# A change to a kernel

A Trainium2 kernel in raw Bass. Each change is traced through the code before it is run; then its result is given, and at the end why.

## The inputs

From the reference program:

~~~python
D_MODEL = 1024
BATCH = 1
SEQ = 1024
DEPTH = 1
DEC_BATCH = 8
DEC_SEQ = 1
PAST_LEN = 8192
PAGE_SIZE = 128
N_META = 16
RMS_EPS = 1e-6
MLA_HEADS = 16
Q_LORA = 384
KV_LORA = 256
NOPE_DIM = 64
ROPE_DIM = 32
V_DIM = D_MODEL // MLA_HEADS
ROPE_THETA = 10000.0
Q_BLOCK = 128
MLA_SCALE = (NOPE_DIM + ROPE_DIM) ** -0.5
NEG_BIG = -1e30
GDN_HEADS = 8
GDN_DK = 128
GDN_DV = D_MODEL // GDN_HEADS
GDN_KEY = GDN_HEADS * GDN_DK
GDN_VAL = GDN_HEADS * GDN_DV
GDN_QKV = 2 * GDN_KEY + GDN_VAL
CONV_W = 4
CHUNK = 64
N_GROUPS = 4
EXPERTS_PER_GROUP = 8
N_EXPERTS = N_GROUPS * EXPERTS_PER_GROUP
TOP_K = 2
D_EXPERT = 256
MOE_BLOCK = 128
OFF_KV = Q_LORA
OFF_QKV = OFF_KV + KV_LORA + ROPE_DIM
OFF_Z = OFF_QKV + GDN_QKV
OFF_B = OFF_Z + GDN_VAL
OFF_A = OFF_B + GDN_HEADS
OFF_GM = OFF_A + GDN_HEADS
OFF_GG = OFF_GM + D_MODEL
D_IN = OFF_GG + D_MODEL
IN_SPLITS = [OFF_KV, OFF_QKV, OFF_Z, OFF_B, OFF_A, OFF_GM, OFF_GG]
kernel_name = 'hybrid_mla_gdn_hmoe_step'
~~~

The reference program's inputs, by name, type and shape:

~~~text
x_prompt: float32 [1, 1024, 1024]
x_sample: float32 [8, 1, 1024]
cache_kv_latent: float32 [1, 640, 128, 256]
cache_k_rope: float32 [1, 640, 128, 32]
page_table: int32 [8, 64]
state_conv: float32 [1, 8, 3, 3072]
state_gdn: float32 [1, 8, 8, 128, 128]
meta_tokens: float32 [16, 1024]
norm_mix: float32 [1, 1024]
w_in: float32 [1, 1024, 6832]
q_norm: float32 [1, 384]
w_uq: float32 [1, 384, 16, 96]
kv_norm: float32 [1, 256]
w_uk: float32 [1, 256, 16, 64]
w_uv: float32 [1, 256, 16, 64]
conv_w: float32 [1, 4, 3072]
a_log: float32 [1, 8]
dt_bias: float32 [1, 8]
gdn_norm: float32 [1, 128]
w_out: float32 [1, 1024, 1024]
norm_ffn: float32 [1, 1024]
w_group: float32 [1, 1024, 4]
b_group: float32 [1, 4]
w_router: float32 [1, 1024, 32]
b_router: float32 [1, 32]
w_gate: float32 [1, 32, 1024, 256]
w_up: float32 [1, 32, 1024, 256]
w_down: float32 [1, 32, 256, 1024]
norm_final: float32 [1024]
~~~

## The kernel

This version passes the check below. Parts that the changes do not touch are left out, as marked.

~~~python
from contextlib import ExitStack
import concourse.bass as bass
from concourse import mybir
F32 = mybir.dt.float32
I32 = mybir.dt.int32
F32R = mybir.dt.float32r
BF16 = mybir.dt.bfloat16
ALU = mybir.AluOpType
ACT = mybir.ActivationFunctionType
AX_X = mybir.AxisListType.X
P = 128
D = 1024
KD = D // P
NS = 8
META = 16
SEQ = 1024
PROMPT = META + SEQ
ROWS = NS + PROMPT
HEAD_ROWS = NS + META
NT = 1 + SEQ // P
TILES = [(0, HEAD_ROWS)] + [(HEAD_ROWS + P * i, P) for i in range(NT - 1)]
CHUNKS = [(NS, META)] + TILES[1:]
EPS = 1e-6
HEADS = 16
QL = 384
KQ = QL // P
CL = 256
NOPE = 64
ROPE = 32
HALF = ROPE // 2
QK = NOPE + ROPE
# ... lines 32 to 44 left out
EXPERTS = GROUPS * PER_GROUP
DE = 256
BLOCKS = (2 * ROWS + EXPERTS * (P - 1) + P - 1) // P
SLOTS = BLOCKS * P
BANK = 512
# ... lines 50 to 64 left out
    def sb(self, name, shape, dt=F32):
        return self.stack.enter_context(self.nc.sbuf_tensor(name, shape, dt))
    def ps(self, name, shape):
        return self.stack.enter_context(self.nc.psum_tensor(name, shape, F32))
    def sem(self, name):
        self.sems.append(self.nc.alloc_semaphore(name=name))
        return self.sems[-1]
# ... lines 72 to 77 left out
def chained(eng, sem):
    count = [0]
    def link(ins):
        count[0] += 1
        ins.then_inc(sem, 1)
        eng.wait_ge(sem, count[0])
# ... lines 84 to 88 left out
        last = nc.tensor.matmul(out, lhs[a], rhs[b], start=(start and i == 0), stop=(stop and i == 2))
    return last
def load_constants(k):
# ... lines 92 to 98 left out
    with k.scope() as s:
        rows = s.sb("vec_rows", [P, P])
# ... lines 101 to 103 left out
        with nc.Block() as block:
            @block.sync
            def _(sp):
# ... lines 107 to 109 left out
                sp.dma_start(rows[V_CONV:V_MIX, :], d["conv_w"].rearrange("a w (j p) -> (a w j) p", p=P)).then_inc(c_loaded, 16)
                sp.dma_start(rows[V_MIX:V_Q, :], d["norm_mix"].rearrange("a (j p) -> (a j) p", p=P)).then_inc(c_loaded, 16)
                sp.dma_start(rows[V_Q:V_GDN, :], d["q_norm"].rearrange("a (j p) -> (a j) p", p=P)).then_inc(c_loaded, 16)
                sp.dma_start(rows[V_GDN:V_GDN + 1, :], d["gdn_norm"]).then_inc(c_loaded, 16)
            @block.vector
            def _(dve):
# ... lines 116 to 118 left out
                nc.vector.memset(rows[:], 0.0).then_inc(c_zero, 1)
# ... lines 120 to 122 left out
            def _(pe):
                pe.wait_ge(c_loaded, 6 * 16)
                nc.tensor.transpose(turned[:], rows[:], k.ident[:]).then_inc(c_turned, 1)
def normalise_input(k):
    nc, d = k.nc, k.dram
    with k.scope() as s:
# ... lines 129 to 135 left out
        zeroed, masked, hi_kept, lo_made = (s.sem(f"na_{n}") for n in ("zeroed", "masked", "hi_kept", "lo_made"))
        squared, meaned, inverted, rooted, scaled, turn_done, kept = (s.sem(f"na_{n}") for n in (
            "squared", "meaned", "inverted", "rooted", "scaled", "turned", "kept"))
        with nc.Block() as block:
            @block.sync
            def _(sp):
                for t, (r0, n) in enumerate(TILES):
# ... lines 143 to 145 left out
                    if t == 0:
                        sp.dma_start(x[0:NS, 0, :], d["x_sample"].rearrange("b t d -> (b t) d")).then_inc(loaded[0], 16)
                        sp.dma_start(x[NS:HEAD_ROWS, 0, :], d["meta_tokens"]).then_inc(loaded[0], 16)
# ... lines 149 to 151 left out
            def _(pool):
                nc.gpsimd.memset(k.qd[:, 0, :], 0.0)
                nc.gpsimd.memset(k.kvd[:, 0, :], 0.0).then_inc(zeroed, 1)
            @block.scalar
            def _(act):
# ... lines 157 to 160 left out
                def keep_hi(t):
                    r0, n = TILES[t]
                    act.wait_ge(masked, t + 1)
                    nc.scalar.copy(k.hT_hi[:, :, r0:r0 + n], m[:, :, 0:n]).then_inc(hi_kept, 1)
# ... lines 165 to 175 left out
            def _(dve):
# ... lines 177 to 189 left out
                for t, (r0, n) in enumerate(TILES):
                    dve.wait_ge(squared, t + 1)
                    nc.vector.tensor_scalar(mean[0:n, t:t + 1], ss[0:n, t:t + 1], 1.0 / D, EPS,
                                            ALU.mult, ALU.add).then_inc(meaned, 1)
# ... lines 194 to 213 left out
def project_input(k):
    nc, d = k.nc, k.dram
    w_in = d["w_in"][0].rearrange("(c p) n -> p c n", p=P)
    projT = d["projT"].rearrange("(g c) p t -> g p c t", c=4)
    with k.scope() as s:
# ... lines 219 to 229 stand in the diff
                (OFF_BA, 2 * GH, [(r0, n, t) for t, (r0, n) in enumerate(CHUNKS)] + [(0, NS, NT)],
                 lambda n, t: k.ba[0:n, t, :])]
        token_units = sum(len(j[2]) for j in jobs)
        assert token_units % 2 == 0
        J = len(jobs)
        runs = [(OFF_QKV, 0, 2, ACT.Copy), (OFF_QKV + 2 * BANK, 2, 4, ACT.Copy), (OFF_QKV + 6 * BANK, 6, 2, ACT.Silu), (OFF_G, 8, 4, ACT.Sigmoid)]
        with nc.Block() as block:
            @block.sync
            def _(sp):
                def load(before, c0, n, first):
                    for x in range(4):
                        if not first or x >= 2:
                            sp.wait_ge(w_split, before * 4 + (x - 1))
                        sp.dma_start(piece[:, x % 2, :, 0:n], w_in[:, 2 * x:2 * x + 2, bass.ds(c0, n)]).then_inc(piece_loaded[x % 2], 16)
                for i, (c0, n, tiles, _) in enumerate(jobs):
                    load(i, c0, n, i == 0)
# ... lines 246 to 250 left out
            def _(pe):
# ... lines 252 to 262 left out
                for _, g0, ng, _ in runs:
                    with pe.Fori(0, ng // 2) as i:
                        for h in range(2):
                            slot = (J + h) % 2
# ... lines 267 to 276 left out
            def _(dve):
                def split_weights(slot, n, before):
                    for x in range(4):
# ... lines 280 to 286 left out
                        nc.vector.tensor_tensor(w_lo[:, slot, 2 * x:2 * x + 2, 0:n], mine, m[:, :, 0:n], ALU.subtract).then_inc(w_split, 1)
# ... lines 288 to 297 left out
            def _(act):
                unit = 0
                for i, (c0, n, tiles, to) in enumerate(jobs):
                    for r0, m, t in tiles:
                        act.wait_ge(acc_ready, unit + 1)
                        nc.scalar.activation(to(m, t), acc[0:m, unit % 2, 0, 0:n], ACT.Copy).then_inc(acc_kept, 1)
                        unit += 1
                for _, g0, ng, func in runs:
                    with act.Fori(0, ng // 2) as i:
                        for h in range(2):
                            if g0:
                                act.wait_ge(stored[h], i * 16 + 16 * (g0 // 2))
                            for c4 in range(4):
                                u = 4 * (g0 + h) + c4
                                act.wait_ge(acc_ready, i * 8 + (token_units + u + 1))
                                for b, (a0, a1) in enumerate(SPANS):
                                    last = nc.scalar.activation(out[:, h, c4, a0:a1], acc[:, u % 2, b, 0:a1 - a0], func)
# ... lines 315 to 323 stand in the diff
                            pool.wait_ge(acc_kept, i * 8 + (token_units + 4 * (g0 + h) + 4))
                            pool.dma_start(projT[bass.ds(i * 2 + (g0 + h), 1)].rearrange("g p c t -> p (g c) t"),
                                           out[:, h]).then_inc(stored[h], 16)
# ... lines 327 to 332 stand in the diff
        state_rows = s.sb("cv_state_rows", [3 * NS, 3 * D])
        stateT = s.sb("cv_stateT", [P, GC, 3 * NS])
        x = s.sb("cv_x", [P, 4, ROWS])
        y = s.sb("cv_y", [P, 4, ROWS])
        tail = s.sb("cv_tail", [NS, 3 * D])
        tail_p = s.sb("cv_tail_p", [3, 3 * D])
        norm = s.sb("cv_norm", [P, 4, ROWS])
        tail_ps = s.ps("cv_tail_ps", [NS, 2, BANK])
        sum_ps = s.ps("cv_sum_ps", [P, 2, 3, BANK])
# ... lines 342 to 354 left out
        with nc.Block() as block:
# ... lines 356 to 369 left out
            def _(dve):
# ... lines 371 to 380 left out
                for j in range(GC):
# ... lines 382 to 386 left out
                    for i in range(3):
# ... lines 388 to 391 left out
                        nc.vector.scalar_tensor_tensor(out=yj[:, 0:NS], in0=earlier(j, 2 - i), scalar=w(j, 2 - i),
                                                       in1=yj[:, 0:NS], op0=ALU.mult, op1=ALU.add).then_inc(
# ... lines 394 to 421 left out
            def _(pe):
# ... lines 423 to 438 left out
                for j in range(GC):
# ... lines 440 to 443 left out
                    nc.tensor.transpose(tail_ps[0:3, j % 2, P:2 * P], x[:, j % 4, ROWS - 3:], k.ident[:]).then_inc(tail_turned, 1)
                    if j in BATCH:
                        sums(BATCH[j])
def gdn_gates(k):
    nc, d = k.nc, k.dram
    NB = NT + 1
    with k.scope() as s:
# ... lines 451 to 456 left out
        loaded, step, acted = s.sem("gg_loaded"), s.sem("gg_step"), s.sem("gg_acted")
        sums = s.sem("gg_sums")
        sums_kept, diffed = s.sem("gg_sums_kept"), s.sem("gg_diffed")
        with nc.Block() as block:
# ... lines 461 to 494 left out
            def _(pe):
# ... lines 496 to 499 left out
                nc.tensor.matmul(t_ps[:, 0, :], k.ones[0:META, :], k.g[0:META, 0, :], start=True, stop=True).then_inc(sums, 1)
def gdn_prompt(k):
    nc, d = k.nc, k.dram
    with k.scope() as s:
        levels = s.sb("gp_levels", [P, 7, P])
        S = s.sb("gp_state", [P, GH, DK])
# ... lines 506 to 509 left out
        consts, zeroed = s.sem("gp_consts"), s.sem("gp_zeroed")
# ... lines 511 to 527 left out
        with nc.Block() as block:
# ... lines 529 to 541 left out
            def _(pe):
# ... lines 543 to 547 left out
                for c in range(NT):
# ... lines 549 to 581 left out
                    for l in range(1, LV[c]):
# ... lines 583 to 598 left out
                        if l == 2:
# ... lines 600 to 602 left out
                            else:
                                pe.wait_ge(zeroed, 1)
# ... lines 605 to 625 left out
            def _(dve):
                nc.vector.memset(S[:], 0.0).then_inc(zeroed, 1)
                dve.wait_ge(consts, 16)
                for c in range(NT):
# ... lines 630 to 647 left out
                    nc.vector.tensor_tensor(ktok[0:n], ps[0][0:n], k.left[0:n, c, :].unsqueeze(2).to_broadcast([n, GH, P]), ALU.mult).then_inc(ktok_kept, 1)
# ... lines 649 to 655 left out
                    for l in range(1, LV[c]):
# ... lines 657 to 663 left out
                        if l == 2:
# ... lines 665 to 668 left out
                            nc.vector.tensor_tensor(r[0:n], r[0:n], k.beta[0:n, c, :].unsqueeze(2).to_broadcast([n, GH, P]), ALU.mult).then_inc(r_ready, 1)
# ... lines 670 to 672 left out
                    nc.vector.tensor_tensor(S[:], decayed[:], ps[2][:], ALU.add).then_inc(S_ready, 1)
            @block.gpsimd
            def _(pool):
                pool.wait_ge(consts, 16)
                pool.wait_ge(zeroed, 1)
                for c in range(NT):
                    sl, n = cols(c)
                    pool.wait_ge(local, 4 * c + 4)
                    for l in range(LV[c]):
# ... lines 682 to 686 left out
                        nc.gpsimd.tensor_tensor(B[0:n, :, 0:n], LT[0:n, :, 0:n],
                                                levels[0:n, l, 0:n].unsqueeze(1).to_broadcast([n, GH, n]), ALU.mult).then_inc(masked, 1)
                        if l == 1:
                            pool.wait_ge(exps, 2 * c + 1)
                            for i, to in ((GH, kg), (0, qg)):
                                nc.gpsimd.tensor_tensor(to[:, :, 0:n], k.convT[:, i:i + GH, sl], row_exp[:, :, 0:n], ALU.mult).then_inc(scaled_k, 1)
                        if l == 2:
                            if c:
                                pool.wait_ge(S_ready, c)
                            nc.gpsimd.tensor_tensor(decayed[:], S[:], k.total_exp[:, c, :].unsqueeze(2).to_broadcast([P, GH, DK]), ALU.mult).then_inc(S_decayed, 1)
# ... lines 697 to 718 left out
def gdn_sample(k):
# ... lines 720 to 722 left out
    with k.scope() as s:
        S = k.sample_state
# ... lines 725 to 734 left out
        rows = s.ps("gs_rows", [pairs, 2, P])
        upd = s.ps("gs_upd", [P, 2, 4, P])
        loaded, stored = s.sem("gs_loaded"), s.sem("gs_stored")
        pe_step, step, scaled, owned, updated, added = (s.sem(f"gs_{n}") for n in ("pe_step", "step", "scaled", "owned", "updated", "added"))
        with nc.Block() as block:
# ... lines 740 to 749 left out
            def _(pe):
# ... lines 751 to 753 left out
                nc.tensor.transpose(rows[:, 0, :], kq[:, 0], k.ident[:]).then_inc(pe_step, 1)
# ... lines 755 to 759 left out
                nc.tensor.transpose(rows[:, 1, :], delta[:], k.ident[:]).then_inc(pe_step, 1)
# ... lines 761 to 766 left out
            def _(pool):
                pool.wait_ge(step, 2)
                pool.wait_ge(pe_step, 2)
                for h in range(GH):
                    nc.gpsimd.tensor_tensor(S[:, :, h, :], S[:, :, h, :], gb[:, 0, h, :].unsqueeze(2).to_broadcast([P, NS, DK]), ALU.mult).then_inc(scaled, 1)
            @block.vector
            def _(dve):
# ... lines 774 to 792 left out
                V.tensor_tensor(oT[:], qs[:], t[:], ALU.add).then_inc(step, 1)
                dve.wait_ge(pe_step, 3)
                V.tensor_copy(drow[:], rows[:, 1, :]).then_inc(step, 1)
                dve.wait_ge(step, 7)
                def pick(g):
                    if g >= 2:
                        dve.wait_ge(updated, g - 1)
                    V.tensor_tensor(own[:, g % 2], drow[:].unsqueeze(1).to_broadcast([pairs, 4, P]),
                                    k.ident[0:pairs, 4 * g:4 * g + 4].unsqueeze(2).to_broadcast([pairs, 4, P]), ALU.mult).then_inc(owned, 1)
                pick(0)
                for g in range(N4):
# ... lines 804 to 809 left out
                    V.tensor_tensor(mine, mine, upd[:, g % 2], ALU.add).then_inc(added, 1)
# ... lines 811 to 816 left out
        squared, summed, logged, rooted, step, done = (s.sem(f"ge_{n}") for n in ("squared", "summed", "logged", "rooted", "step", "done"))
# ... lines 818 to 875 left out
def mla_latents(k):
    nc, d = k.nc, k.dram
    with k.scope() as s:
# ... lines 879 to 886 left out
        loaded, step, acted, turn_done, turn_kept = (s.sem(f"ml_{n}") for n in ("loaded", "step", "acted", "turned", "kept"))
        stored = s.sem("ml_stored")
        with nc.Block() as block:
            @block.sync
            def _(sp):
# ... lines 892 to 896 left out
                for c in range(KQ):
                    sp.dma_start(k.wuq[:, c, :, 0:QK], d["w_uq"][0, c * P:(c + 1) * P]).then_inc(k.w_loaded, 16)
                sp.dma_start(k.wuk[:], d["w_uk"][0].rearrange("(c p) h n -> p c (h n)", p=P)).then_inc(k.w_loaded, 16)
                sp.dma_start(k.turns_of[NOPE:P, :], d["c_ropeT"]).then_inc(k.w_loaded, 16)
                sp.wait_ge(step, 7)
                lat, ro = kvd[:, :, 0:CL], pad[:, :, NOPE:QK]
                for name, src, w in (("latent", lat, CL), ("rope", ro, ROPE)):
                    op, os = d[f"new_{name}_prompt"][0, 0], d[f"new_{name}_sample"][0, :, 0, :]
                    sp.dma_start(os, src[0:NS, 0, :]).then_inc(stored, 16)
                    sp.dma_start(op[0:META], src[NS:HEAD_ROWS, 0, :]).then_inc(stored, 16)
                    sp.dma_start(op[META:].rearrange("(t p) c -> p t c", p=P), src[:, 1:, :]).then_inc(stored, 16)
                sp.wait_ge(stored, 16 * 6)
            @block.vector
            def _(dve):
# ... lines 911 to 915 left out
                cos, sin = rope[:, :, 0:HALF], rope[:, :, HALF:ROPE]
# ... lines 917 to 932 left out
                for t, (r0, n) in enumerate(TILES):
# ... lines 934 to 937 left out
                    nc.vector.tensor_tensor(k.qlT[:, :, r0:r0 + n], bank[:, 1, 0:KQ * P].rearrange("p (c r) -> p c r", c=KQ)[:, :, 0:n],
                                            k.vecT[:, V_Q:V_GDN].unsqueeze(2).to_broadcast([P, KQ, n]), ALU.mult).then_inc(turn_kept, 1)
            @block.scalar
            def _(act):
                act.wait_ge(step, 1)
                act.wait_ge(loaded, 64)
                at = 0
                for t, (r0, n) in enumerate(TILES):
                    for i, (src, w) in enumerate(((kvd, CL), (qd, QL))):
                        if at:
                            act.wait_ge(acted, at)
# ... lines 949 to 953 left out
            def _(pe):
                pe.wait_ge(step, 7)
                for t, (r0, n) in enumerate(TILES):
# ... lines 957 to 961 left out
                    nc.tensor.transpose(bank[0:QK, 0, 2 * P:2 * P + n], pad[0:n, t, :], eye)
                    for c in range(KQ):
                        last = nc.tensor.transpose(bank[:, 1, c * P:c * P + n], qd[0:n, t, c * P:(c + 1) * P], eye)
                    last.then_inc(turn_done, 1)
def attend_prompt(k):
    nc, d = k.nc, k.dram
    PAIRS = HEADS // 2
    PER = 2 * NT
# ... lines 970 to 999 stand in the diff
            hp, i = divmod(u, PER)
            t, a = divmod(i, 2)
            n = CHUNKS[t][1]
            kl = META + P * t
            base = 0 if a == 0 else 3 * BANK - max(0, kl - 2 * BANK)
            return hp, t, a, n, kl, base
        groups, first = [], []
        for u in range(U):
# ... lines 1008 to 1011 left out
        def keys(j):
            return (0, META) if j == 0 else (META + P * (j - 1), P)
        def pieces(a, b):
            while a < b:
                e = min(b, (a // BANK + 1) * BANK)
                yield a, e
                a = e
# ... lines 1019 to 1026 stand in the diff
                def load(hp):
                    sp.dma_start(gm[:, hp % 2, NS:], d["projT"][GM0 + hp, :, NS:]).then_inc(pair_loaded[hp % 2], 16)
                    sp.dma_start(mix[:, hp % 2, NS:], d["mixT"][hp, :, NS:]).then_inc(pair_loaded[hp % 2], 16)
                sp.dma_start(future32[:], d["c_future"]).then_inc(loaded, 16)
                load(0)
                load(1)
                for hp in range(PAIRS):
                    sp.wait_ge(mixed, NT * (hp + 1))
                    sp.dma_start(d["mixT"][hp, :, NS:], mix[:, hp % 2, NS:]).then_inc(pair_stored[hp % 2], 16)
                    if hp + 2 < PAIRS:
                        sp.wait_ge(pair_stored[hp % 2], 16 * (hp // 2 + 1))
                        load(hp + 2)
                for i in range(2):
                    sp.wait_ge(pair_stored[i], 16 * PAIRS // 2)
            @block.gpsimd
# ... lines 1042 to 1060 stand in the diff
                    mixes[0] += 1
                    pool.wait_ge(gated, w + 1)
                    pool.wait_ge(roped, turns[0])
                    mine = mix[:, hp % 2, r0:r0 + n]
                    nc.gpsimd.tensor_tensor(mine, mine, og[:, w % 2, 0:n], ALU.add).then_inc(mixed, 1)
                for i in range(4):
# ... lines 1067 to 1077 stand in the diff
                    if u >= 5 and u % 2 == 1:
                        mix_in((u - 5) // 2)
# ... lines 1080 to 1102 stand in the diff
                                nc.tensor.matmul(mid[:, a * HEAD_ROWS:(a + 1) * HEAD_ROWS], k.wuq[:, c, 2 * hp + a, :], k.qlT[:, c, 0:HEAD_ROWS],
                                                 start=(c == 0), stop=(c == KQ - 1))
                        for c in range(2):
                            last = nc.tensor.matmul(mid[:, 2 * HEAD_ROWS:2 * HEAD_ROWS + META], k.wuk[:, c, hp * P:(hp + 1) * P], k.latT[:, c, NS:HEAD_ROWS],
                                                    start=(c == 0), stop=(c == 1))
                    last.then_inc(mid_made, 1)
                def make_values(j):
# ... lines 1110 to 1113 left out
                    for b in range(2):
                        for c in range(2):
                            last = nc.tensor.matmul(sc[0:n, 3 * (j % 2) + b, :], k.latT[:, c, r0:r0 + n], k.wuv[:, c, b * BANK:(b + 1) * BANK],
                                                    start=(c == 0), stop=(c == 1))
                    last.then_inc(v_made, 1)
                def scores(u, middle):
                    hp, t, a, n, kl, base = shape(u)
                    r0, slot = CHUNKS[t][0], 2 * (hp % 2) + a
# ... lines 1122 to 1128 stand in the diff
                            last = nc.tensor.matmul(scf[0:n, x:e], eye[0:n, 0:n], future[0:n, x - m0:e - m0], start=False, stop=True, skip_group_check=True)
                    return last
                def has_middle(u):
                    return shape(u)[4] > 2 * BANK
# ... lines 1133 to 1142 left out
                def values(w):
                    hp, t = divmod(w, NT)
# ... lines 1145 to 1148 left out
                    for j in range(t + 1):
                        kn = keys(j)[1]
                        for a in range(2):
                            h = 2 * hp + a
                            last = nc.tensor.matmul(op[a * NOPE:(a + 1) * NOPE, 0:n], val[0:kn, j, h * NOPE:(h + 1) * NOPE],
# ... lines 1154 to 1157 left out
                for j in range(NT):
                    make_values(j)
                    if j < STEPS:
                        make(0, j)
                pe.wait_ge(v_kept_a, NT)
                pe.wait_ge(v_kept_v, NT)
# ... lines 1164 to 1217 stand in the diff
                    dve.wait_ge(scored, u + 1)
                    nc.vector.reduce_max(mx[0:n, i:i + 1], scf[0:n, base:base + kl], AX_X).then_inc(maxed, 1)
                    dve.wait_ge(maxed, u + 1)
                    nc.vector.tensor_scalar(nm[0:n, i:i + 1], mx[0:n, i:i + 1], -MLA_SCALE, None, ALU.mult).then_inc(negated, 1)
                def normalise(u):
                    hp, t, a, n, kl, base = shape(u)
# ... lines 1224 to 1228 left out
                def gate(w):
                    hp, t = divmod(w, NT)
# ... lines 1231 to 1240 left out
                for j in range(NT):
                    n = CHUNKS[j][1]
                    dve.wait_ge(v_made, j + 1)
                    nc.vector.tensor_copy(val[0:n, j, 0:BANK], sc[0:n, 3 * (j % 2), :]).then_inc(v_kept_v, 1)
                    if j < STEPS:
                        take(0, j)
                for u in range(U + 4):
                    if u >= 5 and u % 2 == 1:
                        gate((u - 5) // 2)
                    if 1 <= u <= U:
                        normalise(u - 1)
                    if u < U:
                        softmax_max(u)
                        if step_of(u):
                            take(*step_of(u))
# ... lines 1256 to 1275 stand in the diff
                    for g in range(first[u], first[u + 1]):
                        x0, x1 = groups[g][1:]
                        act.wait_ge(p_turned, g + 1)
                        if w >= 2 and g == first[u]:
                            act.wait_ge(valued, w - 1)
                        if x0 == 0:
                            last = nc.scalar.copy(pT[0:META, w % 2, a, 0, 0:n], tp[0:META, g % 2, 0, 0:n])
                        lo = max(x0, 1)
                        if x1 > lo:
                            last = nc.scalar.copy(pT[:, w % 2, a, lo:x1, 0:n], tp[:, g % 2, lo - x0:x1 - x0, 0:n])
                        last.then_inc(pT_kept, 1)
                act.wait_ge(k.w_loaded, 16 * 6)
                w = k.wuq[:].rearrange("p c h n -> p (c h) n")
                nc.scalar.copy(w[:, :, QK:QK + HALF], w[:, :, NOPE + HALF:QK])
                nc.scalar.copy(w[:, :, QK + HALF:P], w[:, :, NOPE:NOPE + HALF]).then_inc(swapped, 1)
                for j in range(NT):
                    n = CHUNKS[j][1]
                    act.wait_ge(v_made, j + 1)
                    nc.scalar.copy(val[0:n, j, BANK:], sc[0:n, 3 * (j % 2) + 1, :]).then_inc(v_kept_a, 1)
                    if j < STEPS:
                        take(0, j)
                for u in range(U + 2):
                    if u >= 2:
                        keep_turned(u - 2)
                    if u < U:
                        hp, t, a, n, kl, base = shape(u)
# ... lines 1302 to 1309 left out
def attend_sample(k):
    nc, d = k.nc, k.dram
    R = 8
    G = PAGES * PAGE // (P * R)
    STEPS = 2 * G
    W = HEADS
    with k.scope() as s:
# ... lines 1317 to 1329 left out
        wuk = spare[:, 0:2 * HEADS * NOPE].rearrange("p (c n) -> p c n", c=2)
# ... lines 1331 to 1343 left out
        sc = s.ps("as_s", [P, 2, BANK])
        pp = s.ps("as_pp", [P, R, P])
        vp = s.ps("as_v", [P, BANK])
        scf = sc[:].rearrange("p a n -> p (a n)")
# ... lines 1348 to 1357 left out
        with nc.Block() as block:
            @block.sync
            def _(sp):
                sp.dma_start(table[:], d["page_table"].rearrange("b n -> (b n)").partition_broadcast(P)).then_inc(placed, 16)
                sp.dma_start(place[:], d["c_place"]).then_inc(placed, 16)
                sp.dma_start(wuk, d["w_uk"][0].rearrange("(c p) h n -> p c (h n)", p=P)).then_inc(loaded, 16)
# ... lines 1364 to 1371 left out
            def _(pool):
# ... lines 1373 to 1379 left out
                for t in range(STEPS):
# ... lines 1381 to 1389 left out
                    for b4 in range(4):
                        b = 4 * (t % 2) + b4
                        at = bass.IndirectOffsetOnAxis(ap=rows_of[:, t // 2, b:b + 1], axis=0)
                        nc.gpsimd.indirect_dma_start(out=lat[:, t % 3, b4, :], out_offset=None, in_=lat_rows, in_offset=at).then_inc(pages[t % 3], 16)
                        nc.gpsimd.indirect_dma_start(out=rop[:, t % 3, b4, :], out_offset=None, in_=rop_rows, in_offset=at).then_inc(pages[t % 3], 16)
                regroup(STEPS - 1)
            def chunk_kept(eng, g):
                half, c = divmod(g, 9)
                if c % 2 == 0:
                    eng.wait_ge(kept_a, 5 * half + c // 2 + 1)
                else:
                    eng.wait_ge(kept_v, 4 * half + c // 2 + 1)
            @block.tensor
            def _(pe):
# ... lines 1404 to 1417 left out
                nc.tensor.transpose(vp[0:ROPE, 272:272 + NS], k.new_row[:, CL:CK], k.ident[0:NS, 0:NS]).then_inc(set_pe, 1)
# ... lines 1419 to 1437 left out
                def score(t, half):
                    q = t % 2
                    pe.wait_ge(kept_a, 10 * t + 5 * half + 5)
                    pe.wait_ge(kept_v, 8 * t + 4 * half + 4)
# ... lines 1442 to 1502 left out
            def _(dve):
# ... lines 1504 to 1507 left out
                for i in range(4):
                    rows = slice(32 * i, 32 * i + 32)
# ... lines 1510 to 1512 left out
                for i in range(4):
                    rows = slice(32 * i, 32 * i + 32)
# ... lines 1515 to 1517 left out
                nc.vector.tensor_scalar(rows_of[:], gap[:], float(PAGE // R), place[:, 1:2], ALU.mult, ALU.add).then_inc(rows_made, 1)
# ... lines 1519 to 1521 left out
                for u in range(8):
                    dve.wait_ge(set_pe, u + 1)
                    nc.vector.tensor_copy(wukT[:, 2 * u:2 * u + 2, :], tp[0:NOPE, u % 2, :].rearrange("p (h c) -> p h c", h=2)).then_inc(setup, 1)
# ... lines 1525 to 1531 left out
                def keep(t, half):
                    for c in range(1, 9, 2):
                        g = 18 * t + 9 * half + c
                        dve.wait_ge(turned, g + 1)
                        if t:
                            dve.wait_ge(scored, 2 * (t - 1) + half + 1)
                        nc.vector.tensor_copy(cT[:, half, c, :], tp[:, g % 3, :]).then_inc(kept_v, 1)
# ... lines 1539 to 1548 left out
                def collect(t):
                    q, x = t % 2, (t // 2) % 2
                    dve.wait_ge(pv_done, t + 1)
                    nc.vector.scalar_tensor_tensor(out=acc[:, q, :], in0=acc[:, q, :], scalar=corr[:, q, x:x + 1], in1=vp[:, 0:CL],
                                                   op0=ALU.mult, op1=ALU.add).then_inc(acc_kept, 1)
                for t in range(STEPS):
# ... lines 1555 to 1561 left out
                    nc.vector.reduce_max(mh[:, 0:1], sc[:, 0, :], AX_X).then_inc(halfmax, 1)
# ... lines 1563 to 1565 left out
                    nc.vector.reduce_max(mh[:, 1:2], sc[:, 1, :], AX_X).then_inc(halfmax, 1)
# ... lines 1567 to 1580 left out
                dve.wait_ge(acc_kept, STEPS)
# ... lines 1582 to 1603 left out
            def _(act):
                def keep(t, half):
                    for c in range(0, 9, 2):
                        g = 18 * t + 9 * half + c
                        act.wait_ge(turned, g + 1)
                        if t:
                            act.wait_ge(scored, 2 * (t - 1) + half + 1)
                        nc.scalar.copy(cT[:, half, c, :], tp[:, g % 3, :]).then_inc(kept_a, 1)
                def keep_p(t):
# ... lines 1613 to 1615 left out
                    nc.scalar.copy(pT[:, 0:4, :], pp[:, 0:4, :]).then_inc(p_kept_a, 1)
                for t in range(STEPS):
# ... lines 1618 to 1626 left out
                    nc.scalar.activation(pr[:], scf, ACT.Exp, bias=nm[:, q, x:x + 1], scale=MLA_SCALE, accum_out=rs[:, q, x:x + 1]).then_inc(expd, 1)
# ... lines 1628 to 1632 left out
def project_output(k):
    nc, d = k.nc, k.dram
    NL = GROUPS + EXPERTS
    with k.scope() as s:
# ... lines 1637 to 1655 left out
        with nc.Block() as block:
            @block.sync
            def _(sp):
# ... lines 1659 to 1667 left out
                def load_mix(i):
                    a, e = MIX_PARTS[i]
                    rows = slice(TILES[a][0], TILES[e - 1][0] + TILES[e - 1][1])
# ... lines 1671 to 1781 left out
def route(k):
    nc, d = k.nc, k.dram
    with k.scope() as s:
        before = s.sb("ro_before", [P, P])
# ... lines 1786 to 1788 left out
        zero = s.sb("ro_zero", [P, BLOCKS], I32)
# ... lines 1790 to 1793 left out
        base = s.sb("ro_base", [P, NT + 1, EXPERTS])
# ... lines 1795 to 1801 left out
        loaded, step, acted, summed = s.sem("ro_loaded"), s.sem("ro_step"), s.sem("ro_acted"), s.sem("ro_summed")
        exps_asked, weights_asked, counted, placed = (s.sem(f"ro_{n}") for n in ("exps_asked", "weights_asked", "counted", "placed"))
        cleared, zeroed, scattered = s.sem("ro_cleared"), s.sem("ro_zeroed"), s.sem("ro_scattered")
# ... lines 1805 to 1899 left out
def experts(k):
# ... lines 1901 to 1905 left out
    with k.scope() as s:
# ... lines 1907 to 1929 left out
        def turns(eng, body):
# ... lines 1931 to 2065 left out
def combine(k):
    nc, d = k.nc, k.dram
    with k.scope() as s:
# ... lines 2069 to 2075 left out
        half, added, squared, meaned, inverted, rooted, normed = (s.sem(f"co_{n}") for n in (
# ... lines 2077 to 2153 left out
        k.q0T = k.sb("q0T", [QK, HEADS, NS])
        k.new_row = k.sb("new_row", [NS, CK])
        with k.scope() as s:
            k.latT = s.sb("latT", [P, 2, ROWS])
            k.qlT = s.sb("qlT", [P, KQ, ROWS])
            k.ropeT = s.sb("ropeT", [QK, ROWS])
            k.turns_of = s.sb("turns_of", [P, ROWS])
            k.wuq = s.sb("wuq", [P, KQ, HEADS, P])
            k.wuk = s.sb("wuk", [P, 2, HEADS * NOPE])
# ... lines 2163 to 2171 left out
        k.turns = k.sb("turns", [1, 1], I32)
# ... lines 2173 to 2199 left out
    for t, (r0, n) in enumerate(TILES):
# ... lines 2201 to 2238 left out
~~~

## The check

Each version is built for the chip and then run in the instruction-level simulator with its race detector on. The run must end, and the outputs must be finite and agree with the reference within bounds. A version can fail by a data race, a semaphore race, a deadlock, NaN or inf, wrong values, a read of memory that it has not written, or a refusal by the build. The simulator fills memory that was never written with NaN and refuses most reads of bytes that still belong to an earlier tile.

## Change 1, to the kernel above

~~~diff
--- before.py
+++ after.py
@@ -219,11 +219,13 @@
         w_hi, w_lo = (s.sb(f"pi_w_{n}", [P, 2, KD, BANK], F32R) for n in ("hi", "lo"))
         piece, m = s.sb("pi_piece", [P, 2, 2, BANK]), s.sb("pi_m", [P, 2, BANK])
         out = s.sb("pi_out", [P, 2, 4, ROWS])
+        zero = s.sb("pi_zero", [P, P])
         acc = s.ps("pi_acc", [P, 2, 3, BANK])
         piece_loaded = [s.sem(f"pi_piece_loaded{i}") for i in range(2)]
         acc_ready, acc_kept = s.sem("pi_acc_ready"), s.sem("pi_acc_kept")
         stored = [s.sem(f"pi_stored{i}") for i in range(2)]
         latents_out, masked, w_split = s.sem("pi_latents_out"), s.sem("pi_masked"), s.sem("pi_w_split")
+        zero_made, zeroed = s.sem("pi_zero_made"), s.sem("pi_zeroed")
         whole = [(r0, n, t) for t, (r0, n) in enumerate(TILES)]
         jobs = [(0, QL, whole, lambda n, t: k.qd[0:n, t, :]),
                 (QL, CK, whole, lambda n, t: k.kvd[0:n, t, :]),
@@ -315,9 +317,14 @@
                                 last.then_inc(acc_kept, 1)
             @block.gpsimd
             def _(pool):
+                nc.gpsimd.memset(zero[:], 0.0).then_inc(zero_made, 1)
                 pool.wait_ge(acc_kept, 2 * NT)
                 pool.dma_start(d["latents"][:, :, 0:QL], k.qd[:]).then_inc(latents_out, 16)
                 pool.dma_start(d["latents"][:, :, QL:], k.kvd[:]).then_inc(latents_out, 16)
+                pool.wait_ge(zero_made, 1)
+                with pool.Fori(2 * ROWS // P, BLOCKS) as b:
+                    pool.dma_start(d["expert_out"][bass.ds(b * P, P), :].rearrange("p (x n) -> p x n", n=P),
+                                   zero[:].unsqueeze(1).to_broadcast([P, D // P, P])).then_inc(zeroed, 16)
                 for _, g0, ng, _ in runs:
                     with pool.Fori(0, ng // 2) as i:
                         for h in range(2):
@@ -327,6 +334,7 @@
                 for h in range(2):
                     pool.wait_ge(stored[h], 16 * 6)
                 pool.wait_ge(latents_out, 32)
+                pool.wait_ge(zeroed, 16 * (BLOCKS - 2 * ROWS // P))
 def convolve(k):
     nc, d = k.nc, k.dram
     with k.scope() as s:
@@ -970,30 +978,28 @@
     U = PAIRS * PER
     W = PAIRS * NT
     STEPS = 7
-    STEP_AT = {2: 0, 3: 1, 4: 2, 5: 3, 6: 4, 8: 5, 10: 6}
+    STEP_AT = {2: 0, 3: 1, 4: 2, 5: 3, 6: 4, 7: 5, 8: 6}
+    STEP_BANK = (2, 1, 4, 2, 1, 4, 2)
     HALVES = [(HEAD_ROWS, HEAD_ROWS + BANK), (HEAD_ROWS + BANK, ROWS)]
     with k.scope() as s:
         val = s.sb("at_val", [P, NT, D])
-        qT = s.sb("at_qT", [QK, 4, ROWS])
+        qT = s.sb("at_qT", [P, 4, ROWS])
         keyT = s.sb("at_keyT", [QK, 4, PROMPT])
         future32, future, eye = s.sb("at_future32", [P, P]), s.sb("at_future", [P, P], BF16), s.sb("at_eye", [P, P], BF16)
         gm, mix = s.sb("at_gm", [P, 2, ROWS]), s.sb("at_mix", [P, 2, ROWS])
         p = s.sb("at_p", [P, 3, PROMPT])
         pT = s.sb("at_pT", [P, 2, 2, NT, P])
         og = s.sb("at_og", [P, 2, P])
-        tc, ts = (s.sb(f"at_{n}", [P, 2, BANK]) for n in ("tc", "ts"))
-        zero = s.sb("at_zero", [P, P])
+        tc, ts = (s.sb(f"at_{n}", [QK, BANK]) for n in ("tc", "ts"))
         mx, nm, l, il = (s.sb(f"at_{n}", [P, 2]) for n in ("mx", "nm", "l", "il"))
         sc = s.ps("at_sc", [P, 5, BANK])
         scf = sc[:].rearrange("p b n -> p (b n)")
-        mid = sc[:, 2, :]
         tp = s.ps("at_tp", [P, 2, 4, P])
         op = s.ps("at_op", [P, BANK])
         loaded, eyes, swapped, spread = (s.sem(f"at_{n}") for n in ("loaded", "eyes", "swapped", "spread"))
         pair_loaded, pair_stored = ([s.sem(f"at_{n}{i}") for i in range(2)] for n in ("pair_loaded", "pair_stored"))
         v_made, v_kept_a, v_kept_v = (s.sem(f"at_{n}") for n in ("v_made", "v_kept_a", "v_kept_v"))
-        mid_made, mid_kept_a, mid_kept_v, roped = (s.sem(f"at_{n}") for n in ("mid_made", "mid_kept_a", "mid_kept_v", "roped"))
-        zero_made, zeroed = s.sem("at_zero_made"), s.sem("at_zeroed")
+        mid_made, mid_kept_a, mid_kept_v, half_roped, roped = (s.sem(f"at_{n}") for n in ("mid_made", "mid_kept_a", "mid_kept_v", "half_roped", "roped"))
         scored, maxed, negated, expd, inverted, normed = (s.sem(f"at_{n}") for n in ("scored", "maxed", "negated", "expd", "inverted", "normed"))
         p_turned, pT_kept, valued, gated, mixed = (s.sem(f"at_{n}") for n in ("p_turned", "pT_kept", "valued", "gated", "mixed"))
         def shape(u):
@@ -1019,8 +1025,12 @@
         def step_of(u):
             hp, i = divmod(u, PER)
             return (hp + 1, STEP_AT[i]) if i in STEP_AT and hp + 1 < PAIRS else None
-        def rope_step(hp, step):
-            return 5 * hp + (step if step < 4 else 4)
+        def mid_of(hp, step):
+            return sc[:, STEP_BANK[step] if hp else 2, :]
+        def wait_kept(eng, hp, step):
+            eng.wait_ge(mid_kept_a, STEPS * hp + step + 1)
+            if hp or step > 3:
+                eng.wait_ge(mid_kept_v, 3 * hp + max(0, step - 3))
         with nc.Block() as block:
             @block.sync
             def _(sp):
@@ -1042,19 +1052,28 @@
             def _(pool):
                 mixes, turns = [0], [0]
                 def turn_rope(hp, step):
-                    r = rope_step(hp, step)
-                    turns[0] += 1
+                    slot = 2 * (hp % 2)
+                    pool.wait_ge(mid_kept_a, STEPS * hp + step + 1)
                     if mixes[0]:
                         pool.wait_ge(mixed, mixes[0])
-                    pool.wait_ge(mid_kept_v, STEPS * hp + step + 1)
+                    if turns[0]:
+                        pool.wait_ge(roped, turns[0])
                     if step < 4:
-                        a, half = divmod(step, 2)
-                        c0, c1 = HALVES[half]
-                        nc.gpsimd.tensor_tensor(qT[NOPE:QK, 2 * (hp % 2) + a, c0:c1], tc[NOPE:QK, r % 2, 0:c1 - c0], ts[NOPE:QK, r % 2, 0:c1 - c0], ALU.add).then_inc(roped, 1)
+                        c0, c1 = HALVES[step % 2]
+                        x, y = (qT[rows, slot + step // 2, c0:c1] for rows in (slice(NOPE, QK), slice(QK, P)))
+                        cos, sin = k.turns_of[NOPE:QK, c0:c1], k.turns_of[QK:P, c0:c1]
+                        z, zs = (v[NOPE:QK, :] for v in (tc, ts))
                     else:
-                        x, y = (v[NOPE:QK, r % 2, 0:2 * HEAD_ROWS].rearrange("p (a r) -> p a r", a=2) for v in (tc, ts))
-                        nc.gpsimd.tensor_tensor(k.q0T[NOPE:QK, 2 * hp:2 * hp + 2, :], x[:, :, 0:NS], y[:, :, 0:NS], ALU.add)
-                        nc.gpsimd.tensor_tensor(qT[NOPE:QK, 2 * (hp % 2):2 * (hp % 2) + 2, 0:HEAD_ROWS], x, y, ALU.add).then_inc(roped, 1)
+                        x, y = (qT[rows, slot:slot + 2, 0:HEAD_ROWS] for rows in (slice(NOPE, QK), slice(QK, P)))
+                        cos, sin = (k.turns_of[rows, 0:HEAD_ROWS].unsqueeze(1).to_broadcast([ROPE, 2, HEAD_ROWS]) for rows in (slice(NOPE, QK), slice(QK, P)))
+                        z, zs = (v[NOPE:QK, 0:2 * HEAD_ROWS].rearrange("p (a r) -> p a r", a=2) for v in (tc, ts))
+                    nc.gpsimd.tensor_tensor(z, x, cos, ALU.mult).then_inc(half_roped, 1)
+                    nc.gpsimd.tensor_tensor(zs, y, sin, ALU.mult).then_inc(half_roped, 1)
+                    turns[0] += 1
+                    pool.wait_ge(half_roped, 2 * turns[0])
+                    if step == 6:
+                        nc.gpsimd.tensor_tensor(k.q0T[NOPE:QK, 2 * hp:2 * hp + 2, :], z[:, :, 0:NS], zs[:, :, 0:NS], ALU.add)
+                    nc.gpsimd.tensor_tensor(x, z, zs, ALU.add).then_inc(roped, 1)
                 def mix_in(w):
                     hp, t = divmod(w, NT)
                     r0, n = CHUNKS[t]
@@ -1067,11 +1086,6 @@
                     last = nc.gpsimd.tensor_copy(keyT[NOPE:QK, i, :], k.ropeT[NOPE:QK, NS:])
                 last.then_inc(spread, 1)
                 pool.wait_ge(spread, 1)
-                nc.gpsimd.memset(zero[:], 0.0).then_inc(zero_made, 1)
-                pool.wait_ge(zero_made, 1)
-                with pool.Fori(2 * ROWS // P, BLOCKS) as b:
-                    pool.dma_start(d["expert_out"][bass.ds(b * P, P), :].rearrange("p (x n) -> p x n", n=P),
-                                   zero[:].unsqueeze(1).to_broadcast([P, D // P, P])).then_inc(zeroed, 16)
                 for step in (0, 1, 2, 3, 6):
                     turn_rope(0, step)
                 for u in range(U + 4):
@@ -1080,23 +1094,26 @@
                     step = step_of(u) if u < U else None
                     if step and step[1] not in (4, 5):
                         turn_rope(*step)
-                pool.wait_ge(zeroed, 16 * (BLOCKS - 2 * ROWS // P))
             @block.tensor
             def _(pe):
                 def make(hp, step):
-                    at = STEPS * hp + step
-                    if at:
-                        pe.wait_ge(mid_kept_a, at)
-                        pe.wait_ge(mid_kept_v, at)
+                    mid = mid_of(hp, step)
+                    if hp and step >= 3:
+                        wait_kept(pe, hp, step - 3)
+                    elif step:
+                        if hp == 0:
+                            wait_kept(pe, hp, step - 1)
+                    elif hp:
+                        wait_kept(pe, hp - 1, STEPS - 1)
                     if step < 4:
                         a, half = divmod(step, 2)
                         c0, c1 = HALVES[half]
                         for c in range(KQ):
-                            last = nc.tensor.matmul(mid[:], k.wuq[:, c, 2 * hp + a, :], k.qlT[:, c, c0:c1], start=(c == 0), stop=(c == KQ - 1))
+                            last = nc.tensor.matmul(mid, k.wuq[:, c, 2 * hp + a, :], k.qlT[:, c, c0:c1], start=(c == 0), stop=(c == KQ - 1))
                     elif step < 6:
                         c0, c1 = HALVES[step - 4]
                         for c in range(2):
-                            last = nc.tensor.matmul(mid[:], k.wuk[:, c, hp * P:(hp + 1) * P], k.latT[:, c, c0:c1], start=(c == 0), stop=(c == 1))
+                            last = nc.tensor.matmul(mid, k.wuk[:, c, hp * P:(hp + 1) * P], k.latT[:, c, c0:c1], start=(c == 0), stop=(c == 1))
                     else:
                         for a in range(2):
                             for c in range(KQ):
@@ -1122,7 +1139,7 @@
                     for x, e in pieces(base, base + kl):
                         if (x // BANK == 2) != middle:
                             continue
-                        last = nc.tensor.matmul(scf[0:n, x:e], qT[:, slot, r0:r0 + n], keyT[:, slot, x - base:e - base], start=True, stop=False, skip_group_check=True)
+                        last = nc.tensor.matmul(scf[0:n, x:e], qT[0:QK, slot, r0:r0 + n], keyT[:, slot, x - base:e - base], start=True, stop=False, skip_group_check=True)
                     m0 = base + kl - n
                     for x, e in pieces(m0, m0 + n):
                         if (x // BANK == 2) == middle:
@@ -1164,54 +1181,42 @@
                 pe.wait_ge(spread, 1)
                 pe.wait_ge(eyes, 1)
                 for u in range(U + 3):
+                    if u < U and step_of(u):
+                        make(*step_of(u))
                     if 2 <= u < U + 2:
                         turn(u - 2)
                     if u < U:
                         hp, t, a = shape(u)[0:3]
                         if t == 0 and a == 0:
-                            pe.wait_ge(mid_kept_a, STEPS * (hp + 1))
-                            pe.wait_ge(mid_kept_v, STEPS * (hp + 1))
+                            wait_kept(pe, hp, STEPS - 1)
                             pe.wait_ge(roped, 5 * (hp + 1))
+                        if t == 4 and hp + 1 < PAIRS:
+                            wait_kept(pe, hp + 1, 4 + a)
                         if u >= 2:
                             pe.wait_ge(expd, u - 1)
                         last = scores(u, False)
                         if not has_middle(u):
                             last.then_inc(scored, 1)
-                        if step_of(u):
-                            make(*step_of(u))
                     if u >= 4 and u % 2 == 0:
                         values((u - 4) // 2)
                     if u < U and has_middle(u):
                         pe.wait_ge(expd, u)
                         if hp + 1 < PAIRS:
-                            pe.wait_ge(mid_kept_a, STEPS * (hp + 2))
-                            pe.wait_ge(mid_kept_v, STEPS * (hp + 2))
+                            wait_kept(pe, hp + 1, STEPS - 1)
                         scores(u, True).then_inc(scored, 1)
             @block.vector
             def _(dve):
                 def take(hp, step):
-                    at = STEPS * hp + step
-                    dve.wait_ge(mid_made, at + 1)
-                    slot = 2 * (hp % 2)
                     if step < 4:
-                        r = rope_step(hp, step)
-                        c0, c1 = HALVES[step % 2]
-                        if r >= 2:
-                            dve.wait_ge(roped, r - 1)
-                        nc.vector.tensor_tensor(tc[NOPE:QK, r % 2, :], mid[NOPE:QK, :], k.turns_of[NOPE:QK, c0:c1], ALU.mult)
-                        nc.vector.tensor_tensor(ts[NOPE:QK, r % 2, :], mid[QK:P, :], k.turns_of[QK:P, c0:c1], ALU.mult).then_inc(mid_kept_v, 1)
-                    elif step < 6:
+                        return
+                    mid = mid_of(hp, step)
+                    dve.wait_ge(mid_made, STEPS * hp + step + 1)
+                    slot = 2 * (hp % 2) + 1
+                    if step < 6:
                         c0, c1 = HALVES[step - 4]
-                        nc.vector.tensor_copy(keyT[0:NOPE, slot + 1, c0 - NS:c1 - NS], mid[NOPE:P, :]).then_inc(mid_kept_v, 1)
+                        nc.vector.tensor_copy(keyT[0:NOPE, slot, c0 - NS:c1 - NS], mid[NOPE:P, :]).then_inc(mid_kept_v, 1)
                     else:
-                        r = rope_step(hp, step)
-                        if r >= 2:
-                            dve.wait_ge(roped, r - 1)
-                        for to, rows in ((tc, slice(NOPE, QK)), (ts, slice(QK, P))):
-                            nc.vector.tensor_tensor(to[NOPE:QK, r % 2, 0:2 * HEAD_ROWS].rearrange("p (a r) -> p a r", a=2),
-                                                    mid[rows, 0:2 * HEAD_ROWS].rearrange("p (a r) -> p a r", a=2),
-                                                    k.turns_of[rows, 0:HEAD_ROWS].unsqueeze(1).to_broadcast([ROPE, 2, HEAD_ROWS]), ALU.mult)
-                        nc.vector.tensor_copy(keyT[0:NOPE, slot + 1, 0:META], mid[NOPE:P, 2 * HEAD_ROWS:2 * HEAD_ROWS + META]).then_inc(mid_kept_v, 1)
+                        nc.vector.tensor_copy(keyT[0:NOPE, slot, 0:META], mid[NOPE:P, 2 * HEAD_ROWS:2 * HEAD_ROWS + META]).then_inc(mid_kept_v, 1)
                 def softmax_max(u):
                     hp, t, a, n, kl, base = shape(u)
                     i = u % 2
@@ -1256,20 +1261,20 @@
             @block.scalar
             def _(act):
                 def take(hp, step):
-                    at = STEPS * hp + step
-                    act.wait_ge(mid_made, at + 1)
+                    mid = mid_of(hp, step)
+                    act.wait_ge(mid_made, STEPS * hp + step + 1)
                     slot = 2 * (hp % 2)
                     if step < 4:
                         c0, c1 = HALVES[step % 2]
-                        nc.scalar.copy(qT[0:NOPE, slot + step // 2, c0:c1], mid[0:NOPE, :]).then_inc(mid_kept_a, 1)
+                        nc.scalar.copy(qT[:, slot + step // 2, c0:c1], mid).then_inc(mid_kept_a, 1)
                     elif step < 6:
                         c0, c1 = HALVES[step - 4]
                         nc.scalar.copy(keyT[0:NOPE, slot, c0 - NS:c1 - NS], mid[0:NOPE, :]).then_inc(mid_kept_a, 1)
                     else:
-                        q = mid[0:NOPE, 0:2 * HEAD_ROWS].rearrange("p (a r) -> p a r", a=2)
-                        nc.scalar.copy(qT[0:NOPE, slot:slot + 2, 0:HEAD_ROWS], q)
-                        nc.scalar.copy(k.q0T[0:NOPE, 2 * hp:2 * hp + 2, :], q[:, :, 0:NS])
-                        nc.scalar.copy(keyT[0:NOPE, slot, 0:META], mid[0:NOPE, 2 * HEAD_ROWS:2 * HEAD_ROWS + META]).then_inc(mid_kept_a, 1)
+                        q = mid[:, 0:2 * HEAD_ROWS].rearrange("p (a r) -> p a r", a=2)
+                        nc.scalar.copy(k.q0T[0:NOPE, 2 * hp:2 * hp + 2, :], q[0:NOPE, :, 0:NS])
+                        nc.scalar.copy(keyT[0:NOPE, slot, 0:META], mid[0:NOPE, 2 * HEAD_ROWS:2 * HEAD_ROWS + META])
+                        nc.scalar.copy(qT[:, slot:slot + 2, 0:HEAD_ROWS], q).then_inc(mid_kept_a, 1)
                 def keep_turned(u):
                     n = shape(u)[3]
                     w, a = divmod(u, 2)
~~~

### Trace

1. The hunks in order.
 - `project_input` gains `pi_zero` (512 B per partition), `zero_made` and `zeroed`. The memset, the zero-fill `Fori` into `expert_out` and the final wait move there from attention.
 - `STEP_AT` becomes i=2..8 for steps 0..6, and `STEP_BANK` is (2,1,4,2,1,4,2). `qT` grows to 128 rows, and `tc`/`ts` shrink to one 512-column slot.
 - `mid_of` and `wait_kept` are new. `mid_kept_v` now counts 3 per pair.
 - Pool `turn_rope` does the multiplications from `qT`, with `half_roped`.
 - PE `make` gets new waits and is issued before `turn`. There are new waits at t==4, and scores read `qT[0:QK]`.
 - DVE `take` handles only steps 4 to 6. ACT `take` copies all 128 rows of q.

2. Zero fill. ROWS=1048, so 2*ROWS//P=16, and BLOCKS=(2096+4064+127)//128=49 with 32 experts. There are 33 DMAs, so `zeroed` ends at 528, and `16 * (BLOCKS - 2 * ROWS // P)` is 528. The pool waits `zero_made` before the source is read, and the only `zeroed` wait is for the full total. `expert_out` is a separate DRAM tensor from `latents` and `projT`. Waiting inside the block keeps `zero` alive until every DMA has landed.

3. Space. `qT` gains partitions, not bytes per partition. Attention shrinks by 4096 B for `tc`/`ts` and 512 B for `zero`. In `project_input` the growth is 512 B, and the whole total cannot be formed because persistent allocations are left out.

4. Can banks 1, 2 and 4 hold mids at i=2..8?
 - For t=0..3, kl is at most 400, so a=0 uses bank 0 and a=1 (base 1536) uses bank 3.
 - The previous pair's unit 17 has base 1520 and covers banks 2, 3 and 4. At i=1 the PE executed `pe.wait_ge(expd, u - 1)`. With g the index of i=2, that is expd>=g-2, which covers unit g-3, the previous unit 17. Step 0 in bank 2 at g is therefore free of it, and units 16 and 17 are also finished before steps 1 and 2.

5. Reuse among mids, pair hp>=1.
 - Step 0 waits `wait_kept(hp-1, 6)`: mid_kept_a>=7hp, mid_kept_v>=3hp. That frees all three banks for steps 0, 1 and 2.
 - Step 3 (bank 2) waits for step 0, step 4 (bank 1) for step 1, step 5 (bank 4) for step 2, step 6 (bank 2) for step 3. Each pair shares a bank.
 - Pair 0 stays in bank 2 and waits for step-1. For step 5 that is a>=5, v>=1, and DVE has kept step 4. `make_values` uses banks 0, 1, 3 and 4.

6. Scores against mids.
 - At i=8, t=4, kl=528, so bank 1 receives 16 columns. `wait_kept(pe, hp + 1, 4 + a)` with a=0 waits for step 4, the last mid in bank 1. At i=9 a=1 covers 1536..2064, and the wait is for step 5 in bank 4.
 - Bank 2 is scored only at i=16 and 17 (kl=1040), behind `wait_kept(pe, hp + 1, STEPS - 1)`.
 - The last pair has no next mid, and both waits are skipped.

7. Could the order deadlock? DVE takes step s after `softmax_max(u)`, which needs scores(u). PE's wait at i=8 is for step 4, taken at i=6, whose scores are already issued. The i=9 wait needs the take at i=7. `make(6)` at i=8 needs ACT's step 3 from i=5. The tail of ACT's loop body is left out, but no printed wait requires a later unit. No cycle shows.

8. Pool operands.
 - `x` and `cos` start at partition 64, `y` and `sin` at 96, outputs at 64. All are SBUF, so the GpSimd ban on PSUM is respected, and the 32-row shapes agree: [32,512] for steps 0..3, [32,2,24] for step 6.
 - Who orders the `turns_of` load for the pool? ACT waits `k.w_loaded, 16 * 6` before its first `mid_kept_a`, which the pool waits for. The chain closes.

9. Pool hazards. The two products signal `half_roped`, and the add waits for 2*turns (2, 4, ...). The next turn waits `roped, turns[0]` before overwriting z. The unsignalled `q0T` add precedes the signalled add and writes other bytes. The five turns per pair, steps 0, 1, 2, 3 and 6, match `roped, 5 * (hp + 1)`.

10. `qT` reuse. ACT overwrites a slot two pairs later, after `mid_made`. PE issued that make after all scores of the old pair, and it had waited `roped` for that pair. The Trainium skill's tensor-engine page says matmuls complete in program order, so old PE reads and old pool writes are both ordered. Steps 0..3 write columns 24.., step 6 columns 0..23.

11. PSUM readers of one mid.
 - Steps 0..3 have ACT alone. In steps 4 and 5 ACT reads `mid[0:NOPE, :]` and DVE `mid[NOPE:P, :]`: quadrants 0-1 against 2-3.
 - Step 6 differs now. ACT has `q = mid[:, 0:2 * HEAD_ROWS]` and `nc.scalar.copy(qT[:, slot:slot+2, 0:HEAD_ROWS], q)`, which reads partitions 0..127, columns 0..47 of bank 2. DVE's `tensor_copy` reads `mid[NOPE:P, 48:64]` of the same bank.
 - Both engines wait only for `mid_made >= 7*hp+7`. Neither waits for the other's kept semaphore. Before the change ACT's operands stopped at partition 64.

12. Does being two reads save step 11? The Trainium skill's PSUM page says a ScalarE read and a VectorE read on one bank and 32-partition quadrant collide, even at disjoint columns. Quadrants 2 and 3 are shared here. ACT's two earlier copies usually let the small DVE copy finish first. That delay is no ordering.

13. Other bank pairs. At i=8, DVE's `reduce_max` reads banks 0 and 1 while ACT takes step 6 from bank 2. Step 4's bank 1 reads precede those scores. These stay separate.

14. Weighing. Counts, bank rotation and rope chains hold. The one access pair with nothing between it is step 6: ACT's full-height copy against DVE's `keyT` copy in bank 2, quadrants 2 and 3, in all eight pairs, beginning with pair 0. It is a read against a read, so a checker that counts only pairs with a write would let it through and the values would be right. By the stated bank rule it is a conflict, and the likeliest failure is a PSUM bank race.

Verdict before the run: it fails with a data race (chance of passing: 46 in 100).

### Result

The version failed with a data race.

~~~text
PsumBankConflict: PSUM bank conflict (core 0): Activation READ(at_sc) and the earlier DVE READ(at_sc) both use PSUM bank 2, partitions 64-95, and nothing orders them: the earlier instruction is DVE instruction #880 and engine Activation is only synchronized with DVE instructions through #878.
Prior Instruction I-13506 : DVE TensorCopy wait:S[at_mid_made]>=7 out=[dt.float32@at_keyT_set+1040:[[4160, 64], [1, 16]]] in=[dt.float32@at_sc_set+164912:[[2560, 64], [1, 16]]]  update:S[at_mid_kept_v]++1
Current Instruction I-14961 : ACT TensorCopy out=[dt.float32@at_qT_set:[[4192, 128], [1048, 2], [1, 24]]] in=[dt.float32@at_sc_set+1024:[[2560, 128], [1, 48]]]  update:S[at_mid_kept_a]++1
~~~

## Trying a fix

Step 11 found it: DVE #880, the step 6 `keyT` copy of pair 0, and ACT's full-height `q` copy (I-14961) share bank 2, partitions 64-95. ACT knows DVE only through #878. ACT must wait for that copy's `mid_kept_v`, 3 per pair, before reading `q` whole.

~~~diff
--- before.py
+++ after.py
@@ -1275,4 +1275,5 @@
                         nc.scalar.copy(k.q0T[0:NOPE, 2 * hp:2 * hp + 2, :], q[0:NOPE, :, 0:NS])
                         nc.scalar.copy(keyT[0:NOPE, slot, 0:META], mid[0:NOPE, 2 * HEAD_ROWS:2 * HEAD_ROWS + META])
+                        act.wait_ge(mid_kept_v, 3 * hp + 3)
                         nc.scalar.copy(qT[:, slot:slot + 2, 0:HEAD_ROWS], q).then_inc(mid_kept_a, 1)
                 def keep_turned(u):
~~~

The third increment of each pair comes from the DVE copy in question, so both shared quadrants are ordered; the two earlier ACT copies stay in partitions 0-63. The new risk is a deadlock, but DVE's `take` waits only for `mid_made`, and the `softmax_max` before it needs scores whose printed waits ask for earlier exponentials and step 4. ACT's order in left-out lines and a fault in later pairs remain possible. Chance of passing: 86 in 100.

The patched version passed the check.

The run confirms that one ACT wait clears the reported pair and that no deadlock follows; the patched version was not run on a chip. It cures the fault and gives up the overlap of ACT's last step 6 copy with DVE's. "ACT must wait" is too strong: DVE could wait for `mid_kept_a` instead, an order that was not run. "the `softmax_max` before it" exists for later pairs only.

## Why change 1 failed

The deciding rule is in the message and in the Trainium skill's PSUM page: ScalarE and VectorE reads of one bank and 32-partition quadrant collide, even at disjoint columns. Before the change the two engines were kept apart by height, ACT below partition 64 and DVE from 64 up. PE's kept waits protect the next writer and do not order these two reads of one mid. On a chip, reads that overlap in time raise `PSUM_COLLISION` and mostly return wrong data. The chip case was not run.

The trace in hindsight. The forecast before the first run was right. Steps 11 and 12 decided it, with the pair of reads and the rule for them. The result settles the doubt in step 14: this checker reports two reads. It also falls in pair 0, where DVE's take stands in its loop that copies the values into `val`. Step 3 left the full space total open and step 7 the tail of ACT's loop body; the patched version shows that neither stops the build or the run.

To carry over. When a change makes one engine's PSUM read taller, list every other engine's reads and writes of that bank by 32-partition quadrant, and wherever a quadrant is shared require that semaphores order the two accesses, directly or through another engine, even for two reads of disjoint columns.
